# A change to a kernel

A Trainium2 kernel in Tile for eight cores. Each change is traced through the code before it is run; then its result is given, and at the end why.

## The inputs

From the reference program:

~~~python
D_MODEL = 2048
BATCH = 1
SEQ = 256
DEPTH = 2
N_A_LAYERS = DEPTH // 2
N_B_LAYERS = DEPTH - N_A_LAYERS
EPS = 1e-6
GLA_HEADS = 4
GLA_KEY_DIM = D_MODEL // 2
GLA_VAL_DIM = D_MODEL
GLA_HEAD_K = GLA_KEY_DIM // GLA_HEADS
GLA_HEAD_V = GLA_VAL_DIM // GLA_HEADS
GLA_GATE_RANK = 16
GLA_GATE_NORMALIZER = 16.0
GLA_CHUNK = 64
MOBA_HEADS = 16
MOBA_HEAD_DIM = D_MODEL // MOBA_HEADS
MOBA_BLOCK = 256
MOBA_TOPK = 3
MOBA_Q_CHUNK = 32
REL_BUCKETS = 32
REL_MAX_DISTANCE = 128
FFN_HIDDEN = ((8 * D_MODEL // 3 + 255) // 256) * 256
CONV_WIDTH = 3
kernel_name = "yoco_gla_moba_convffn_t5bias"
_drawn_inputs = setup_float32
def setup_float32(seed: int = 0) -> dict:
    key = jax.random.key(0)
    ks = jax.random.split(key, 21)
    f32 = jnp.float32
    def nrm(k, shape, scale):
        return jax.random.normal(k, shape, f32) * scale
    def gain(k, shape):
        return 1.0 + 0.02 * jax.random.normal(k, shape, f32)
    D, KD, VD, R = D_MODEL, GLA_KEY_DIM, GLA_VAL_DIM, GLA_GATE_RANK
    HD = MOBA_HEADS * MOBA_HEAD_DIM
    F = FFN_HIDDEN
    return {
        "x": nrm(ks[0], (BATCH, SEQ, D), 1.0),
        "gla_norm": gain(ks[1], (N_A_LAYERS, D)),
        "gla_w_in": nrm(ks[2], (N_A_LAYERS, D, 2 * KD + 2 * VD), D ** -0.5),
        "gla_gk_w1": nrm(ks[3], (N_A_LAYERS, D, R), D ** -0.5),
        "gla_gk_w2": nrm(ks[4], (N_A_LAYERS, R, KD), R ** -0.5),
        "gla_gk_b": nrm(ks[5], (N_A_LAYERS, KD), 0.1),
        "gla_o_norm": gain(ks[6], (N_A_LAYERS, GLA_HEAD_V)),
        "gla_w_out": nrm(ks[7], (N_A_LAYERS, VD, D), VD ** -0.5),
        "kv_norm": gain(ks[8], (D,)),
        "kv_w": nrm(ks[9], (D, 2 * HD), D ** -0.5),
        "k_norm_w": gain(ks[10], (MOBA_HEAD_DIM,)),
        "moba_norm": gain(ks[11], (N_B_LAYERS, D)),
        "moba_w_q": nrm(ks[12], (N_B_LAYERS, D, HD), D ** -0.5),
        "moba_q_norm": gain(ks[13], (N_B_LAYERS, MOBA_HEAD_DIM)),
        "moba_w_out": nrm(ks[14], (N_B_LAYERS, HD, D), HD ** -0.5),
        "rel_bias": nrm(ks[15], (REL_BUCKETS, MOBA_HEADS), 0.2),
        "ffn_norm": gain(ks[16], (DEPTH, D)),
        "ffn_w_up": nrm(ks[17], (DEPTH, D, 2 * F), D ** -0.5),
        "ffn_conv_w": nrm(ks[18], (DEPTH, CONV_WIDTH, 2 * F), CONV_WIDTH ** -0.5),
        "ffn_conv_b": nrm(ks[19], (DEPTH, 2 * F), 0.02),
        "ffn_w_down": nrm(ks[20], (DEPTH, F, D), F ** -0.5),
    }
def setup_float32(seed=0):
    import zlib
    import numpy as np
    out = dict(_drawn_inputs(seed))
    spreads = {}
    factors = {'gla_o_norm': 4.389,
     'kv_norm': 8.0,
     'k_norm_w': 8.0,
     'moba_norm': 8.0,
     'moba_q_norm': 8.0,
     'ffn_norm': 3.051,
     'ffn_conv_b': 3.02,
     'rel_bias': 3.101}
    for name, (base, spread) in spreads.items():
        noise = np.random.default_rng([zlib.crc32(name.encode()), seed]).standard_normal(out[name].shape)
        drawn = base * np.exp(spread * noise) if base else spread * noise
        out[name] = __import__('jax').numpy.asarray(drawn.astype(out[name].dtype))
    for name, factor in factors.items():
        out[name] = (out[name] * factor).astype(out[name].dtype)
    return out
def setup_inputs():
    return {k: jnp.asarray(v).astype(jnp.bfloat16) for k, v in setup_float32(0).items()}
~~~

## The kernel

This version passes the check below. Parts that the changes do not touch are left out, as marked.

~~~python
import math
import ml_dtypes
import numpy as np
import concourse.bass as bass
from concourse import mybir
ACT = mybir.ActivationFunctionType
ALU = mybir.AluOpType
AX = mybir.AxisListType
BF = mybir.dt.bfloat16
F32 = mybir.dt.float32
HF = mybir.dt.float16
G8 = [list(range(8))]
C8 = ("core_a", "core_b", "hbm")
EPS = 1e-6
H = 128
FH = 704
def input_shard_spec():
    return {
        "gla_gk_w2": (None, None, ("core_a", "core_b")),
        "gla_gk_b": (None, ("core_a", "core_b")),
        "gla_o_norm": (None, "hbm"),
        "gla_w_out": (None, None, C8),
# ... lines 23 to 43 left out
def kernel(tc, ins, outs):
    nc = tc.nc
    out = outs[0]
    mm = nc.tensor.matmul
    V, S, P = nc.vector, nc.scalar, nc.gpsimd
    oh_d = nc.inline_tensor(_bucket_table(), name="oh_tab")
# ... lines 50 to 54 left out
    with ExitStack() as st:
        cst = st.enter_context(tc.sbuf_pool(name="cst", bufs=1))
        wp = st.enter_context(tc.sbuf_pool(name="wp", bufs=1))
        wk = st.enter_context(tc.sbuf_pool(name="wk", bufs=2))
        rcv = st.enter_context(tc.sbuf_pool(name="rcv", bufs=1))
        ps = st.enter_context(tc.psum_pool(name="ps", bufs=1))
        drp = st.enter_context(tc.tile_pool(name="drp", bufs=1, space=bass.MemoryType.DRAM))
        st.enter_context(tc.manual_schedule())
        oall = [rcv.tile([128, 8, 2, H], HF, name=f"oall{i}") for i in range(2)]
        hall = [rcv.tile([128, 8, 2, H], HF, name=f"hall{i}") for i in range(2)]
        o5 = [rcv.tile([128, 8, 2, H], HF, name=f"o5{i}") for i in range(2)]
        hid1 = [rcv.tile([128, 8, 3, H], HF, name=f"hid1{i}") for i in range(2)]
        hid2 = [rcv.tile([128, 8, 3, H], HF, name=f"hid2{i}") for i in range(2)]
# ... lines 68 to 70 left out
        ssr = [rcv.tile([128, 8, 1], F32, name=f"ssr{i}") for i in range(8)]
        idf = cst.tile([128, 128], F32, name="idf")
        P.memset(idf[:], 1.0)
        P.affine_select(out=idf[:], in_=idf[:], pattern=[[1, 128]], compare_op=ALU.is_equal, fill=0.0, base=0, channel_multiplier=-1)
        idb = cst.tile([128, 128], BF, name="idb")
        V.tensor_copy(idb[:], idf[:])
        idh = cst.tile([128, 128], HF, name="idh")
        V.tensor_copy(idh[:], idf[:])
        x = ins["x"]
        xb = wp.tile([128, 5, 2048], BF, name="xb", tag="wd")
        xt = [xb[:, i, :] for i in range(2)]
        xw = [xb[:, 2 + i, :].bitcast(HF).rearrange("p (j t) -> p j t", j=16) for i in range(2)]
        w1 = cst.tile([128, 16, 16], BF, name="w1")
        gnorm = cst.tile([128, 16], BF, name="gnorm")
        nc.sync.dma_start(out=xt[0], in_=x[0, 0:H, :])
        nc.scalar.dma_start(out=xt[1], in_=x[0, H:2 * H, :])
        for i in range(2):
            if i == 0:
                nc.scalar.dma_start(out=gnorm[:], in_=ins["gla_norm"][0, :].rearrange("(p j) -> p j", p=128))
                nc.scalar.dma_start(out=w1[:], in_=ins["gla_gk_w1"][0, :, :].rearrange("(p j) r -> p j r", p=128))
        pid = nc.sync.partition_id()
        head = nc.sync.snap(pid // 2)
        w2 = cst.tile([17, 256], BF, name="w2")
        nc.scalar.dma_start(out=w2[0:16, :], in_=ins["gla_gk_w2"][0, :, :])
        nc.scalar.dma_start(out=w2[16:17, :], in_=ins["gla_gk_b"][0:1, :])
        warm = cst.tile([1, 1], F32, name="warm")
        V.memset(warm[:], 0.0)
        S.activation(warm[:], warm[:], ACT.Exp)
        shared = [t[:] for t in (*oall, *hall, *o5, *hid1, *hid2, *ssr)]
        cc = st.enter_context(tc.collective(replica_groups=G8, shared_outs=shared, sems=32))
        sems = list(cc.sems)
        def bcast(dst, src, a2a=False):
            s = sems.pop(0)
            if a2a:
                n = cc.remote_dma_broadcast_einops(dst, src, remote_sem=s, rearrange="R p S f -> S p R f")
            else:
                n = cc.remote_dma_broadcast_einops(dst, src, remote_sem=s, repeat="R p f -> S p R f")
            cc.wait_inc(s, n, acquire=[dst])
        def w8(nm):
            return wp.tile([128, 16, 256], BF, name=nm, tag="w8", bufs=5)
        wi = ins["gla_w_in"]
        def load_in(nm, off):
            t = w8(nm)
            nc.sync.dma_start(out=t[:], in_=wi[0, :, bass.ds(off, 256)].rearrange("(p j) c -> p j c", p=128))
            return t
        wv = wp.tile([128, 16, 272], BF, name="wv", tag="up01")
        for kh in range(2):
            js = slice(kh * 8, kh * 8 + 8)
            nc.sync.dma_start(out=wv[:, js, 0:256], in_=wi[0, :, bass.ds(pid * 256 + 2048, 256)].rearrange("(p j) c -> p j c", p=128)[:, js, :])
        wq = load_in("wq", head * 256)
        wkk = load_in("wkk", head * 256 + 1024)
        wg = load_in("wg", pid * 256 + 4096)
        vec = cst.tile([12, 128], BF, name="vec")
        relb = cst.tile([33, 2], BF, name="relb")
        V.memset(relb[:], 1.0)
        oht = cst.tile([33, 384], BF, name="oht")
        pmask = cst.tile([128, 8], F32, name="pmask")
        nc.sync.dma_start(out=pmask[:], in_=pm_d[bass.ds(pid, 1), :].partition_broadcast(128))
        xs = cst.tile([128, 2, 256], BF, name="xs")
        nc.sync.dma_start(out=xs[:], in_=x[0, :, bass.ds(pid * 256, 256)].rearrange("(i p) c -> p i c", p=128))
        cvw = cst.tile([16, FH], BF, name="cvw")
        for au in range(2):
            cs = bass.ds(pid * FH + au * 8 * FH, FH)
            nc.sync.dma_start(out=cvw[au * 8:au * 8 + 6, :], in_=ins["ffn_conv_w"][:, :, cs].rearrange("l t c -> (l t) c"))
            nc.sync.dma_start(out=cvw[au * 8 + 6:au * 8 + 8, :], in_=ins["ffn_conv_b"][:, cs])
        def gate(d, g):
            if g is not None:
                tc.add_manual_dep(d.ins, g.ins.name, mybir.DependencyInfo(mybir.DependencyClass.Sync, mybir.DependencyReason.DATA), reason="pace")
        def load_w8(nm, src, g=None):
            t = w8(nm)
            d = nc.sync.dma_start(out=t[:], in_=src.rearrange("(k p) c -> p k c", p=128))
            gate(d, g)
            return t
        CW = (384, 320)
        def up_tiles(L):
            return {(au, ci): wp.tile([128, 16, 384 if (au, ci) != (1, 1) else 320], BF, name=f"up{L}{au}{ci}", tag=f"up{au}{ci}")
                    for ci in range(2) for au in range(2)}
        def up_piece(L, up, n, g=None):
            ci, au, kh = n // 4, (n // 2) % 2, n % 2
            w = CW[ci]
            src = ins["ffn_w_up"][L, kh * 1024:(kh + 1) * 1024, bass.ds(pid * FH + (au * 8 * FH + ci * 384), w)]
            d = nc.sync.dma_start(out=up[au, ci][:, kh * 8:(kh + 1) * 8, 0:w], in_=src.rearrange("(k p) c -> p k c", p=128))
            gate(d, g)
        def load_down(L, g=None):
            if L == 0:
                t = wp.tile([128, 5, 2048], BF, name="wd0", tag="wd")
                th = th0
                wsrc = ins["ffn_w_down"]
                for j in range(5):
                    d = nc.sync.dma_start(out=t[:, j, :], in_=wsrc[0, bass.ds(pid * FH + j * 128, 128), :])
                    gate(d, g)
                nc.sync.dma_start(out=th[64:128, :], in_=wsrc[0, bass.ds(pid * FH + 640, 64), :])
                return t, th
            t = wp.tile([128, 8, 5, 256], BF, name=f"wd{L}", tag="wd")
            th = wp.tile([128, 8, 256], BF, name=f"wdh{L}", tag="wdh")
            cs = bass.ds(pid * 256, 256)
            for c in range(8):
                d = nc.sync.dma_start(out=t[:, c, :, :], in_=ins["ffn_w_down"][L, c * FH:c * FH + 640, cs].rearrange("(j p) n -> p j n", p=128))
                gate(d, g)
            d = nc.sync.dma_start(out=th[64:128, :, :], in_=ins["ffn_w_down"][L, :, cs].rearrange("(c r) n -> r c n", r=FH)[640:704, :, :])
            return t, th
        onf = cst.tile([128, 128], F32, name="onf")
        V.memset(onf[:], 1.0)
        onb = cst.tile([128, 128], BF, name="onb")
        V.memset(onb[:], 1.0)
        nhalf = cst.tile([128, 1], F32, name="nhalf")
        V.memset(nhalf[:], -0.5)
        th0 = wp.tile([128, 2048], BF, name="wdh0", tag="wdh")
        V.memset(th0[0:64, :], 0.0)
        smask = cst.tile([128, 4, 64], F32, name="smask")
# ... lines 181 to 183 left out
        for i in range(2):
            t = cst.tile([17, 128], HF, name=f"tsb{i}")
            V.memset(t[:], 1.0)
            tsb.append(t)
        def mmt(shape, dt=F32, nm="mm"):
            return ps.tile(shape, dt, name=nm, tag="mm", bufs=5)
        def smt(shape, dt=F32, nm="sm"):
            return ps.tile(shape, dt, name=nm, tag="sm", bufs=3)
        def bc2(ap, n):
            return ap.unsqueeze(1).to_broadcast([128, n, ap.shape[-1]])
        def bcast_col(col, nm):
            dg = wk.tile([128, 128], F32, name="dg", tag="dg")
            V.tensor_scalar(dg[:], idf[:], col, None, ALU.mult)
            p = smt([128, 128], nm="bcp")
            mm(p[:], onf[:], dg[:], start=True, stop=True)
            return p
# ... lines 200 to 203 left out
        cw = cst.tile([128, 6, 16], F32, name="cw")
        h = cst.tile([128, 2, 256], F32, name="h")
        rtok = []
        for i in range(2):
            ss = wk.tile([128, 1], F32, name="xss")
            S.activation(xb[:, 4, :], xt[i], ACT.Square, accum_out=ss[:])
            for b in range(2):
                pt = ps.tile([128, 8, 128], BF, name="ptr", tag="mm", bufs=5)
                xv = xt[i].rearrange("t (p j) -> t p j", j=16)
                for j in range(8):
                    nc.tensor.transpose(pt[:, j, :], xv[:, :, b * 8 + j], idb[:])
                V.tensor_tensor(xw[i][:, b * 8:(b + 1) * 8, :], pt[:], gnorm[:, b * 8:(b + 1) * 8].unsqueeze(2).to_broadcast([128, 8, 128]), ALU.mult)
            ms = wk.tile([128, 1], F32, name="xms")
            P.tensor_scalar(ms[:], ss[:], 1.0 / 2048, EPS, ALU.mult, ALU.add)
            rs = cst.tile([128, 1], F32, name=f"xrs{i}")
            P.tensor_tensor(rs[:], ms[:], nhalf[:], ALU.pow)
            rtok.append(rs)
        for r0, r1, ap in ((0, 2, ins["gla_o_norm"][0, :]), (6, 8, ins["ffn_norm"][0, :]), (2, 4, ins["kv_norm"][:]),
                           (4, 6, ins["moba_norm"][0, :]), (8, 10, ins["ffn_norm"][1, :]), (10, 11, ins["k_norm_w"][:]),
                           (11, 12, ins["moba_q_norm"][0, :])):
            P.dma_start(out=vec[r0:r1, :], in_=ap.rearrange("(m p) -> m p", p=128))
        P.dma_start(out=relb[0:32, :], in_=ins["rel_bias"][:, :])
        P.dma_start(out=oht[:], in_=oh_d[:, :])
        vt = []
        tkt = []
        for i in range(2):
            p = mmt([128, 272], nm="pv")
            for j in range(16):
                mm(p[:], xw[i][:, j, :], wv[:, j, :], start=(j == 0), stop=(j == 15))
            v = cst.tile([128, 256], HF, name=f"vt{i}", tag=f"gv{i}")
            S.activation(v[:], p[:, 0:256], ACT.Copy, scale=rtok[i][:])
            vt.append(v)
            t = wk.tile([128, 16], HF, name="tkt")
            V.tensor_scalar(t[:], p[:, 256:272], rtok[i][:], None, ALU.mult)
            tkt.append(t)
        def t_tok(i):
            pt = smt([16, 128], HF, nm="tps")
            nc.tensor.transpose(pt[:], tkt[i][:], idh[:])
            V.tensor_copy(tsb[i][0:16, :], pt[:])
        t_tok(0)
        def proj_T(w, i, nm, mid=None):
            p = mmt([128, 2, 128], nm=nm)
            for m in range(2):
                for j in range(16):
                    mm(p[:, m, :], w[:, j, m * 128:(m + 1) * 128], xw[i][:, j, :], start=(j == 0), stop=(j == 15))
                if mid is not None and m == 0:
                    mid()
            return p
        gke = []
        pgs = []
        def gk_start(i):
            pg = smt([128, 2, 128], nm="gkp")
            for m in range(2):
                mm(pg[:, m, :], w2[:, m * 128:(m + 1) * 128], tsb[i][:], start=True, stop=True)
            e = wk.tile([128, 256], F32, name="gke", tag="s0")
            pgf = pg[:].rearrange("p m t -> p (m t)")
            S.activation(e[:], pgf, ACT.Abs)
            S.activation(e[:], e[:], ACT.Exp, scale=-1.0)
            gke.append(e)
            pgs.append(pgf)
        def gk_mid():
            t_tok(1)
            gk_start(0)
        pqs = [proj_T(wq, 0, "pq", gk_mid)]
        gk_start(1)
        rbc = []
        for i in range(2):
            bp = bcast_col(rtok[i][:], "rb")
            rb = cst.tile([128, 128], F32, name=f"rbc{i}", tag=f"gr{i}")
            V.tensor_copy(rb[:], bp[:])
            rbc.append(rb)
        pqs.append(proj_T(wq, 1, "pq"))
        for i in range(2):
            S.activation(gke[i][:], gke[i][:], ACT.Ln, bias=1.0)
        fq, fi, fe, dch = [], [], [], []
        for i in range(2):
            ls = wk.tile([128, 256], F32, name="gkls", tag="s1")
            V.scalar_tensor_tensor(ls[:], pgs[i], 0.0, gke[i][:], ALU.min, ALU.subtract)
            b = wk.tile([128, 4, 64], F32, name="gkb", tag="s2")
            V.tensor_tensor_scan(b[:].rearrange("p c t -> p (c t)"), smask[:].rearrange("p c t -> p (c t)"), ls[:], 0.0, ALU.mult, ALU.add)
            d = wk.tile([128, 4, 64], F32, name="gkd", tag="s3")
            V.tensor_tensor(d[:], b[:, :, 63:64].to_broadcast([128, 4, 64]), b[:], ALU.subtract)
            eb = wk.tile([128, 2, 128], F32, name=f"eb{i}", tag="s5")
            S.activation(eb[:].rearrange("p m (c t) -> p (m c) t", c=2), b[:], ACT.Exp, scale=1.0 / 16)
            en = wk.tile([128, 2, 128], F32, name=f"en{i}", tag="s6")
            S.activation(en[:].rearrange("p m (c t) -> p (m c) t", c=2), b[:], ACT.Exp, scale=-1.0 / 16)
            ee = wk.tile([128, 2, 128], F32, name=f"ee{i}", tag="s7")
            S.activation(ee[:].rearrange("p m (c t) -> p (m c) t", c=2), d[:], ACT.Exp, scale=1.0 / 16)
            dc = cst.tile([128, 2, 2], F32, name=f"dc{i}")
            V.tensor_copy(dc[:], eb[:].rearrange("p m (c t) -> p m c t", c=2)[:, :, :, 63])
            rb2 = bc2(rbc[i][:], 2)
            V.scalar_tensor_tensor(eb[:], eb[:], 1.0 / 16, rb2, ALU.mult, ALU.mult)
            P.tensor_tensor(en[:], en[:], rb2, ALU.mult)
            P.tensor_tensor(ee[:], ee[:], rb2, ALU.mult)
            fq.append(eb)
            fi.append(en)
            fe.append(ee)
            dch.append(dc)
        qd, KA, KB = [], [], []
        KE = cst.tile([128, 2, 128], F32, name="KE", tag="g0")
        QX = cst.tile([128, 2, 128], F32, name="QX", tag="g1")
        for i in range(2):
            pq = pqs[i]
            q = cst.tile([128, 2, 128], F32, name=f"qd{i}")
            V.tensor_tensor(q[:], pq[:], fq[i][:], ALU.mult)
            qd.append(q)
            if i == 1:
                P.tensor_copy(QX[:, :, 0:64], q[:, :, 0:64])
                P.tensor_tensor(QX[:, :, 64:128], q[:, :, 64:128], dch[1][:, :, 0:1].to_broadcast([128, 2, 64]), ALU.mult)
        for i in range(2):
            pk = proj_T(wkk, i, "pk")
            ka = cst.tile([128, 2, 128], F32, name=f"KA{i}", tag=f"ga{i}")
            kb = cst.tile([128, 2, 128], F32, name=f"KB{i}")
            V.memset(ka[:, :, 64:128], 0.0)
            V.tensor_tensor(ka[:, :, 0:64], pk[:, :, 0:64], fi[i][:, :, 0:64], ALU.mult)
            V.tensor_tensor(kb[:, :, 64:128], pk[:, :, 64:128], fi[i][:, :, 64:128], ALU.mult)
            V.tensor_tensor(kb[:, :, 0:64], pk[:, :, 0:64], fe[i][:, :, 0:64], ALU.mult)
            if i == 0:
                V.tensor_tensor(KE[:, :, 64:128], pk[:, :, 64:128], fe[i][:, :, 64:128], ALU.mult)
                P.tensor_tensor(KE[:, :, 0:64], kb[:, :, 0:64], dch[0][:, :, 1:2].to_broadcast([128, 2, 64]), ALU.mult)
            KA.append(ka)
            KB.append(kb)
        vecs = cst.tile([128, 12], F32, name="vecs")
        qnw = cst.tile([128, 1], F32, name="qnw")
        onw = cst.tile([128, 2], F32, name="onw")
        def small_vecs():
            pvv = smt([128, 12], BF, nm="pvec")
            nc.tensor.transpose(pvv[:], vec[:], idb[0:12, 0:12])
            V.tensor_copy(vecs[:], pvv[:])
            V.tensor_scalar(qnw[:], vecs[:, 11:12], 128.0 ** -0.5, None, ALU.mult)
            V.tensor_scalar(onw[:], vecs[:, 0:2], 0.5, None, ALU.mult)
            for i in range(2):
                pxs = smt([128, 2, 128], BF, nm="pxs")
                for m in range(2):
                    nc.tensor.transpose(pxs[:, m, :], xs[:, i, m * 128:(m + 1) * 128], idb[:])
                V.tensor_copy(h[:, :, i * H:(i + 1) * H], pxs[:])
        bias = cst.tile([128, 2, 256], BF, name="bias")
        skew = cst.tile([128, 2, 384], BF, name="skew", tag="ga0")
        def build_bias():
            rbl = cst.tile([33, 2, 128], BF, name="rbl")
            V.tensor_copy(rbl[:], relb[:].unsqueeze(2).to_broadcast([33, 2, 128]))
            for hd in range(2):
                pb = smt([128, 384], nm="pb")
                mm(pb[:], rbl[:, hd, :], oht[:], start=True, stop=True)
                V.tensor_copy(skew[:, hd, :], pb[:])
        def load_bias():
            scr = drp.tile([2, 128 * 384], BF, name="scr")
            nc.sync.dma_start(out=scr[:, :].rearrange("h (q j) -> q h j", j=384), in_=skew[:])
            nc.sync.dma_start(out=bias[:], in_=scr[:, 127:127 + 128 * 383].rearrange("h (q j) -> q h j", j=383)[:, :, 0:256])
        def conv_params():
            pcw = smt([128, 6, 16], BF, nm="pcw")
            for j in range(5):
                nc.tensor.transpose(pcw[:, j, :], cvw[:, j * 128:(j + 1) * 128], idb[0:16, 0:16])
            pcw2 = smt([128, 2, 16], BF, nm="pcw2")
            nc.tensor.transpose(pcw2[:, 0, :], cvw[:, 576:704], idb[0:16, 0:16])
            nc.tensor.transpose(pcw2[0:64, 1, :], cvw[:, 640:704], idb[0:16, 0:16])
            V.tensor_copy(cw[:, 0:5, 0:8], pcw[:, 0:5, 0:8])
            V.tensor_scalar(cw[:, 0:5, 8:16], pcw[:, 0:5, 8:16], 0.5, None, ALU.mult)
            V.tensor_copy(cw[0:64, 5, 0:8], pcw2[0:64, 1, 0:8])
            V.tensor_scalar(cw[64:128, 5, 0:8], pcw2[64:128, 0, 8:16], 0.5, None, ALU.mult)
        def gla_scores(i, mid=None):
            p = mmt([128, 2, 128], nm="pS")
            for j in range(2):
                mm(p[:, 0, 0:64], KA[i][:, j, :], qd[i][:, j, 0:64], start=(j == 0), stop=(j == 1))
            for j in range(2):
                mm(p[:, 0, 64:128], KB[i][:, j, :], qd[i][:, j, 64:128], start=(j == 0), stop=(j == 1))
            a = cst.tile([128, 128], HF, name=f"att{i}")
            S.copy(a[:], p[:, 0, :])
            P.affine_select(out=a[:], in_=a[:], pattern=[[1, 128]], compare_op=ALU.is_ge, fill=0.0, base=0, channel_multiplier=-1)
            ax = None
            if mid is not None:
                mid()
            if i == 1:
                for j in range(2):
                    mm(p[:, 1, :], KE[:, j, :], QX[:, j, :], start=(j == 0), stop=(j == 1))
                ax = cst.tile([128, 128], HF, name="attx")
                S.copy(ax[:], p[:, 1, :])
            return a, ax
        def gla_out(i, a, ax):
            p = mmt([128, 2, 128], nm="pO")
            for m in range(2):
                if i == 1:
                    mm(p[:, m, :], vt[0][:, m * 128:(m + 1) * 128], ax[:], start=True, stop=False)
                mm(p[:, m, :], vt[i][:, m * 128:(m + 1) * 128], a[:], start=(i == 0), stop=True)
            sq = wk.tile([128, 2, 128], BF, name="osq", tag="s3")
            S.activation(sq[:], p[:], ACT.Square)
            return p, sq
        def col_sum(sq, nm):
            p = smt([128, 1], nm="cs")
            for m in range(2):
                mm(p[:], sq[:, m, :], onb[:, 0:1], start=(m == 0), stop=(m == 1))
            r = wk.tile([128, 1], F32, name="csr")
            d = V.tensor_copy(r[:], p[:])
            return r, d
        ssi = [0]
        def send_ss(rd):
            r, _ = rd
            t = ssr[ssi[0]]
            ssi[0] += 1
            bcast(t[:], r[:])
            return t
        def proj_g(pgt, i, m):
            for j in range(16):
                mm(pgt[:, m, :], wg[:, j, m * 128:(m + 1) * 128], xw[i][:, j, :], start=(j == 0), stop=(j == 15))
        def gla_gate(pgt, p, i):
            g = wk.tile([128, 2, 128], F32, name="gg", tag="s0")
            V.tensor_tensor(g[:], pgt[:], bc2(rbc[i][:], 2), ALU.mult)
            e = wk.tile([128, 2, 128], F32, name="ge", tag="s1")
            S.activation(e[:], g[:], ACT.Tanh, scale=0.5)
            V.scalar_tensor_tensor(e[:], e[:], 1.0, g[:], ALU.add, ALU.mult)
            o = wk.tile([128, 2, 128], F32, name="og", tag="s4")
            for m in range(2):
                V.scalar_tensor_tensor(o[:, m, :], e[:, m, :], onw[:, m:m + 1], p[:, m, :], ALU.mult, ALU.mult)
            return o
        def gla_rstd(sr):
            tmp = wk.tile([128, 8], F32, name="ptmp")
            V.tensor_tensor(tmp[:], sr[:].rearrange("p r o -> p (r o)"), pmask[:], ALU.mult)
            s1 = wk.tile([128, 1], F32, name="ps1")
            V.reduce_sum(s1[:], tmp[:], AX.X)
            V.tensor_scalar(s1[:], s1[:], 1.0 / 512, EPS, ALU.mult, ALU.add)
            P.tensor_tensor(s1[:], s1[:], nhalf[:], ALU.pow)
            return s1
        def gla_send(s1, o, i):
            bp = bcast_col(s1[:], "ob")
            pl = wk.tile([128, 2, 128], HF, name="opl", tag="s7")
            d = V.tensor_tensor(pl[:], o[:], bc2(bp[:], 2), ALU.mult)
            bcast(oall[i][:].rearrange("p c m t -> p c (m t)"), pl[:].rearrange("p m t -> p (m t)"))
            return d
        pgA = mmt([128, 2, 128], nm="pgt")
        proj_g(pgA, 0, 0)
        small_vecs()
        conv_params()
        aA, _ = gla_scores(0)
        proj_g(pgA, 0, 1)
        pA, sqA = gla_out(0, aA, None)
        oA = gla_gate(pgA, pA, 0)
        cA = []
        def mid_a():
            cA.append(col_sum(sqA, "o"))
            cA.append(send_ss(cA[0]))
        aB, axB = gla_scores(1, mid_a)
        rA, srA = cA
        pgB = mmt([128, 2, 128], nm="pgt")
        proj_g(pgB, 1, 0)
        pB, sqB = gla_out(1, aB, axB)
        s1A = gla_rstd(srA)
        dA = gla_send(s1A, oA, 0)
        proj_g(pgB, 1, 1)
        rB = col_sum(sqB, "o")
        srB = send_ss(rB)
        oB = gla_gate(pgB, pB, 1)
        s1B = gla_rstd(srB)
        dB = gla_send(s1B, oB, 1)
        wo = load_w8("wo", ins["gla_w_out"][0, :, :])
        up0 = up_tiles(0)
        for n in range(4):
            up_piece(0, up0, n)
        up_piece(0, up0, 4, rA[1])
        up_piece(0, up0, 5, rB[1])
        up_piece(0, up0, 6, dB)
        def resid_send(p, i, sends):
            sl = slice(i * H, (i + 1) * H)
            V.tensor_tensor(h[:, :, sl], p, h[:, :, sl], ALU.add)
            first = None
            for n, (dst, vi) in enumerate(sends):
                pl = wk.tile([128, 2, 128], HF, name="hpl", tag="s6" if n == 0 else "s5")
                S.activation(pl[:, 0, :], h[:, 0, sl], ACT.Copy, scale=vecs[:, vi:vi + 1])
                d = V.tensor_scalar(pl[:, 1, :], h[:, 1, sl], vecs[:, vi + 1:vi + 2], None, ALU.mult)
                first = first or d
                bcast(dst[:].rearrange("p c m t -> p c (m t)"), pl[:].rearrange("p m t -> p (m t)"))
            sq = wk.tile([128, 2, 128], BF, name="hsq", tag="s7")
            S.activation(sq[:], h[:, :, sl], ACT.Square)
            return sq, d
        def out_proj(w, src, i, nm, mid=None):
            p = mmt([128, 2, 128], nm=nm)
            for m in range(2):
                for k in range(16):
                    mm(p[:, m, :], w[:, k, m * 128:(m + 1) * 128], src[i][:, k // 2, k % 2, :], start=(k == 0), stop=(k == 15))
                if mid is not None and m == 0:
                    mid()
            return p
        def tok_stat(ssx):
            s1 = wk.tile([128, 1], F32, name="ts1", bufs=4)
            V.reduce_sum(s1[:], ssx[:].rearrange("p r o -> p (r o)"), AX.X)
            V.tensor_scalar(s1[:], s1[:], 1.0 / 2048, EPS, ALU.mult, ALU.add)
            return s1
        def tok_rstd(ms):
            rs = wk.tile([128, 1], F32, name="trs", bufs=4)
            P.tensor_tensor(rs[:], ms[:], nhalf[:], ALU.pow)
            return rs
# ... lines 494 to 497 left out
        def ss_a():
            ssx[0] = send_ss(col_sum(sqa, "h"))
        pb_ = out_proj(wo, oall, 1, "pwo", ss_a)
        sqb, gB = resid_send(pb_[:], 1, [(hall[1], 6)])
        hbuf = cst.tile([128, 11, 2 + 256], HF, name="hbuf")
        V.memset(hbuf[:, :, 0:2], 0.0)
        class Up:
            def __init__(self, L, i, up, send):
                self.L, self.i, self.up, self.send = L, i, up, send
                self.rb = wk.tile([128, 128], F32, name="frb", tag="frb")
                self.pay = [wk.tile([128, 3, 128], HF, name=f"hp{k}", tag=f"s{4 + k}") for k in range(2)]
                self.lo = 2 + i * H
                self.pend = None
                self.last = None
                self.ps = {}
            def stats(self):
                rs = tok_rstd(tok_stat(ssx[self.i]))
                bp = bcast_col(rs[:], "fb")
                S.copy(self.rb[:], bp[:])
            def wcol(self, j, au, t):
                L = self.L
                if j == 5:
                    au = 0
                c = au * 8 + (L * 3 + t if t < 3 else 6 + L)
                return cw[:, j, c:c + 1]
            def mm(self, j, hook=None):
                i, up = self.i, self.up
                p = mmt([128, 2, 128], nm="pup")
                ci, o = j // 3, (j % 3) * 128
                na = 2 if j < 5 else 1
                for au in range(na):
                    w = 128
                    for k in range(16):
                        mm(p[:, au, :], up[au, ci][:, k, o:o + w], hall[i][:, k // 2, k % 2, :], start=(k == 0), stop=(k == 15))
                    if hook is not None and au == 0:
                        hook()
                self.ps[j] = p
            def ew(self, j):
# ... lines 536 to 538 left out
                acc = wk.tile([128, 2, 128], F32, name="acc", tag=f"s{j % 2}")
# ... lines 540 to 543 left out
                if na == 2:
                    u0 = wk.tile([128, 128], F32, name="u0", tag="s7")
# ... lines 546 to 553 left out
                si = wk.tile([128, 2, 128], F32, name="si", tag="s2")
# ... lines 555 to 578 left out
        def ss_b():
            csb.append(col_sum(sqb, "h"))
            ssx[1] = send_ss(csb[-1])
            if len(csb) == 1:
                up_piece(0, up0, 7, csb[0][1])
                load_bias()
        def run_up(seq):
            prev = None
            for u, j, hook in seq:
                u.mm(j, hook)
                if prev is not None:
                    prev[0].ew(prev[1])
                prev = (u, j)
            prev[0].ew(prev[1])
        def uh_copy():
            V.tensor_copy(up0[0, 1][:, :, 320:384], up0[1, 1][:, :, 256:320])
        def stats_a():
            uA.stats()
            lw["wd"] = load_down(0)
            lw["kvk"] = load_w8("wkvk", ins["kv_w"][:, bass.ds(pid * 256, 256)])
            lw["kvv"] = load_w8("wkvv", ins["kv_w"][:, bass.ds(pid * 256 + 2048, 256)])
            lw["qq"] = load_w8("wqq", ins["moba_w_q"][0, :, :])
            lw["mo"] = load_w8("wmo", ins["moba_w_out"][0, :, :])
# ... lines 602 to 626 left out
        def sum8(i):
            p = mmt([128, 2, 128], nm="ps8")
            for r in range(8):
                mm(p[:].rearrange("p m t -> p (m t)"), idh[:], dnr[i][:, r, :], start=(r == 0), stop=(r == 7))
            return p
# ... lines 632 to 635 left out
        def hookD():
            p = sum8(0)
            st2[0] = resid_send(p[:], 0, [(hall[0], 2), (oall[0], 4)])
        kB = down0(uB, 1, hookD)
        ssx[0] = send_ss(col_sum(st2[0][0], "h"))
        kn = cst.tile([128, 2, 256], HF, name="kn", tag="g0")
# ... lines 642 to 645 left out
        def pr(p, o, w, src, i):
            for k in range(16):
                mm(p[:], src[i][:, k // 2, k % 2, :], w[:, k, :], start=(k == 0), stop=(k == 15))
        def stat(i):
            ms = tok_stat(ssx[i])
            rsx[i] = tok_rstd(ms)
            etx[i] = wk.tile([128, 1], F32, name="et")
            V.tensor_scalar(etx[i][:], ms[:], EPS, None, ALU.mult)
        def pvm(i):
            pv = mmt([128, 256], nm="pmv")
            pr(pv, 0, wkvv, hall, i)
            v = cst.tile([128, 256], HF, name=f"vm{i}", tag=f"gv{i}")
            S.activation(v[:], pv[:], ACT.Copy, scale=rsx[i][:])
            vm[i] = v
        def squares(p, o):
            ss = wk.tile([128, 2], F32, name=f"qss{o}")
            sq = wk.tile([128, 128], BF, name="qsq", tag="s0")
            for a in range(2):
                S.activation(sq[:], p[:, a * 128:(a + 1) * 128], ACT.Square, accum_out=ss[:, a:a + 1])
            return ss
        def norm(i, p, o, ss):
            V.tensor_scalar(ss[:], ss[:], 1.0 / 128, etx[i][:], ALU.mult, ALU.add)
            P.tensor_tensor(ss[:], ss[:], nhalf[:].to_broadcast([128, 2]), ALU.pow)
            y = wk.tile([128, 2, 128], HF, name="qy", tag="s5" if o else "s6")
            V.tensor_tensor(y[:], p[:].rearrange("p (a f) -> p a f", a=2), ss[:].unsqueeze(2).to_broadcast([128, 2, 128]), ALU.mult)
            return y
        def norm_T(i, y, isk):
            pt = smt([128, 2, 128], HF, nm="qkT")
            for a in range(2):
                nc.tensor.transpose(pt[:, a, :], y[:, a, :], idh[:])
            if isk:
                V.tensor_scalar(kn[:, :, i * H:(i + 1) * H], pt[:], vecs[:, 10:11], None, ALU.mult)
            else:
                qn[i] = cst.tile([128, 2, 128], HF, name=f"qn{i}", tag=f"gr{i}")
                V.tensor_scalar(qn[i][:], pt[:], qnw[:], None, ALU.mult)
        def scores(i):
            ns = 128 * (i + 1)
            p = mmt([128, 2, ns], nm="psc")
            nm = wk.tile([128, 2], F32, name="nmx")
            pe = wk.tile([128, 2, 256], BF, name="pe", tag="s2")
            sm = wk.tile([128, 2], F32, name="psum")
            for hd in range(2):
                mm(p[:, hd, :], qn[i][:, hd, :], kn[:, hd, 0:ns], start=True, stop=False)
                mm(p[:, hd, :], idb[:], bias[:, hd, 256 - ns:256], start=False, stop=True)
                V.tensor_reduce(nm[:, hd:hd + 1], p[:, hd, :], AX.X, ALU.max, negate=True)
                S.activation(pe[:, hd, 0:ns], p[:, hd, :], ACT.Exp, bias=nm[:, hd:hd + 1], accum_out=sm[:, hd:hd + 1])
            return pe, sm
        def soft_T(i, pesm):
            pe, sm = pesm
            ns = 128 * (i + 1)
            ptt = smt([128, 2, 2, 128], BF, nm="ptt")
            pts = wk.tile([128, 2, 2, 128], BF, name="pts", tag="s3")
            for hd in range(2):
                V.reciprocal(sm[:, hd:hd + 1], sm[:, hd:hd + 1])
                V.tensor_scalar(pe[:, hd, 0:ns], pe[:, hd, 0:ns], sm[:, hd:hd + 1], None, ALU.mult)
                for s in range(i + 1):
                    nc.tensor.transpose(ptt[:, hd, s, :], pe[:, hd, s * 128:(s + 1) * 128], idb[:])
                S.copy(pts[:, hd, 0:i + 1, :], ptt[:, hd, 0:i + 1, :])
            return pts
        def attn_out(i, pts):
            po = mmt([128, 2, 128], nm="pmo")
            for hd in range(2):
                for s in range(i + 1):
                    mm(po[:, hd, :], vm[s][:, hd * 128:(hd + 1) * 128], pts[:, hd, s, :], start=(s == 0), stop=(s == i))
            pl = wk.tile([128, 2, 128], HF, name="mopl", tag="s4")
            d = V.tensor_copy(pl[:], po[:])
            bcast(o5[i][:].rearrange("p c m t -> p c (m t)"), pl[:].rearrange("p m t -> p (m t)"))
            return d
        pkA = mmt([128, 256], nm="pk")
        pr(pkA, 256, wkvk, hall, 0)
        ksA = squares(pkA, 256)
# ... lines 717 to 719 left out
        kyA = norm(0, pkA, 256, ksA)
        pqA = mmt([128, 256], nm="pq")
        pr(pqA, 0, wqq, oall, 0)
        qsA = squares(pqA, 0)
        cs1 = col_sum(st2[1][0], "h")
        ssx[1] = send_ss(cs1)
        up_piece(1, up1, 4, cs1[1])
        up_piece(1, up1, 5, cs1[1])
# ... lines 728 to 758 left out
        def h3_tok():
            for i in range(2):
                pt = smt([128, 256], nm="h3p")
                for m in range(2):
                    nc.tensor.transpose(pt[:, m * 128:(m + 1) * 128], h[:, m, i * H:(i + 1) * H], idf[:])
                S.copy(h3t[:, i, :], pt[:])
        def uh_copy1():
            V.tensor_copy(up1[0, 1][:, :, 320:384], up1[1, 1][:, :, 256:320])
# ... lines 767 to 769 left out
        for i in range(2):
            fo = o5[i][:].bitcast(BF).rearrange("p c m t -> p (c m t)")
            for q in range(2):
# ... lines 773 to 784 left out
                ob = wk.tile([128, w], BF, name="ob", tag="s4")
# ... lines 786 to 790 left out
~~~

## The check

Each version is built for the chip and then run in the instruction-level simulator with its race detector on. The run must end, and the outputs must be finite and agree with the reference within bounds. A version can fail by a data race, a semaphore race, a deadlock, NaN or inf, wrong values, a read of memory that it has not written, or a refusal by the build. The simulator fills memory that was never written with NaN and refuses most reads of bytes that still belong to an earlier tile. Tile gives a tile its slot at its first write; tiles of one tag take their slots in the order in which the code first writes them, while other ready work may be reordered; a deadlock over slots is found when the kernel is built. The race detector takes semaphore waits and drains, with what follows from them, as order. Queue order serves between TensorE's matmuls and transposes, except in the row-tile case below; on another engine it does not order a compute instruction's write after an earlier compute instruction's read, whatever the distance. It also counts as data races, when nothing orders them, two engines on one PSUM bank and 32-partition quadrant, reads included; two matmuls from different row tiles of one tiling mode into one bank and quadrant; and two Pool instructions in which different Q7 cores both read or both write the same 16 partitions, the cores being counted from each operand's start partition. A wait on an engine's compute instruction covers its earlier compute instructions. Most reads of SBUF or PSUM bytes last written under another tensor's name are refused, padding included.

## Change 1, to the kernel above

~~~diff
--- before.py
+++ after.py
@@ -79,6 +79,7 @@
         x = ins["x"]
         xb = wp.tile([128, 5, 2048], BF, name="xb", tag="wd")
         xt = [xb[:, i, :] for i in range(2)]
+        xwa = xb[:, 2:4, :].bitcast(HF).rearrange("p i (j t) -> p i j t", j=16)
         xw = [xb[:, 2 + i, :].bitcast(HF).rearrange("p (j t) -> p j t", j=16) for i in range(2)]
         w1 = cst.tile([128, 16, 16], BF, name="w1")
         gnorm = cst.tile([128, 16], BF, name="gnorm")
@@ -93,9 +94,7 @@
         w2 = cst.tile([17, 256], BF, name="w2")
         nc.scalar.dma_start(out=w2[0:16, :], in_=ins["gla_gk_w2"][0, :, :])
         nc.scalar.dma_start(out=w2[16:17, :], in_=ins["gla_gk_b"][0:1, :])
-        warm = cst.tile([1, 1], F32, name="warm")
-        V.memset(warm[:], 0.0)
-        S.activation(warm[:], warm[:], ACT.Exp)
+        S.preload_act_table_set("natural_log_exp_and_others")
         shared = [t[:] for t in (*oall, *hall, *o5, *hid1, *hid2, *ssr)]
         cc = st.enter_context(tc.collective(replica_groups=G8, shared_outs=shared, sems=32))
         sems = list(cc.sems)
@@ -128,7 +127,7 @@
         nc.sync.dma_start(out=pmask[:], in_=pm_d[bass.ds(pid, 1), :].partition_broadcast(128))
         xs = cst.tile([128, 2, 256], BF, name="xs")
         nc.sync.dma_start(out=xs[:], in_=x[0, :, bass.ds(pid * 256, 256)].rearrange("(i p) c -> p i c", p=128))
-        cvw = cst.tile([16, FH], BF, name="cvw")
+        cvw = cst.tile([16, FH], BF, name="cvw", tag="cvw")
         for au in range(2):
             cs = bass.ds(pid * FH + au * 8 * FH, FH)
             nc.sync.dma_start(out=cvw[au * 8:au * 8 + 6, :], in_=ins["ffn_conv_w"][:, :, cs].rearrange("l t c -> (l t) c"))
@@ -240,17 +239,19 @@
             pt = smt([16, 128], HF, nm="tps")
             nc.tensor.transpose(pt[:], tkt[i][:], idh[:])
             V.tensor_copy(tsb[i][0:16, :], pt[:])
+        pbc = smt([128, 2, 128], nm="rb")
+        for i in range(2):
+            dg = wk.tile([128, 128], F32, name="dg", tag="dg")
+            V.tensor_scalar(dg[:], idf[:], rtok[i][:], None, ALU.mult)
+            mm(pbc[:, i, :], onf[:], dg[:], start=True, stop=True)
+        rbc = cst.tile([128, 2, 128], F32, name="rbc")
         t_tok(0)
-        def proj_T(w, i, nm, mid=None):
-            p = mmt([128, 2, 128], nm=nm)
-            for m in range(2):
-                for j in range(16):
-                    mm(p[:, m, :], w[:, j, m * 128:(m + 1) * 128], xw[i][:, j, :], start=(j == 0), stop=(j == 15))
-                if mid is not None and m == 0:
-                    mid()
-            return p
-        gke = []
-        pgs = []
+        t_tok(1)
+        V.tensor_copy(rbc[:], pbc[:])
+        def proj_T(p, w, m, j0=0, j1=16):
+            for j in range(j0, j1):
+                mm(p[:, m, :, :], w[:, j, m * 128:(m + 1) * 128], xwa[:, :, j, :], start=(j == 0), stop=(j == 15))
+        pgs, gke = [], []
         def gk_start(i):
             pg = smt([128, 2, 128], nm="gkp")
             for m in range(2):
@@ -259,23 +260,23 @@
             pgf = pg[:].rearrange("p m t -> p (m t)")
             S.activation(e[:], pgf, ACT.Abs)
             S.activation(e[:], e[:], ACT.Exp, scale=-1.0)
+            S.activation(e[:], e[:], ACT.Ln, bias=1.0)
             gke.append(e)
             pgs.append(pgf)
-        def gk_mid():
-            t_tok(1)
-            gk_start(0)
-        pqs = [proj_T(wq, 0, "pq", gk_mid)]
+        pq = mmt([128, 2, 2, 128], nm="pq")
+        proj_T(pq, wq, 0, 0, 4)
+        gk_start(0)
+        proj_T(pq, wq, 0, 4, 8)
         gk_start(1)
-        rbc = []
-        for i in range(2):
-            bp = bcast_col(rtok[i][:], "rb")
-            rb = cst.tile([128, 128], F32, name=f"rbc{i}", tag=f"gr{i}")
-            V.tensor_copy(rb[:], bp[:])
-            rbc.append(rb)
-        pqs.append(proj_T(wq, 1, "pq"))
-        for i in range(2):
-            S.activation(gke[i][:], gke[i][:], ACT.Ln, bias=1.0)
-        fq, fi, fe, dch = [], [], [], []
+        proj_T(pq, wq, 0, 8, 16)
+        proj_T(pq, wq, 1)
+        pk = mmt([128, 2, 2, 128], nm="pk")
+        proj_T(pk, wkk, 0)
+        proj_T(pk, wkk, 1)
+        fqd = cst.tile([128, 2, 2, 2, 128], F32, name="fqd", tag="hb")
+        fq = fqd[:, 0]
+        fi, fe, dch = [], [], []
+        bs = []
         for i in range(2):
             ls = wk.tile([128, 256], F32, name="gkls", tag="s1")
             V.scalar_tensor_tensor(ls[:], pgs[i], 0.0, gke[i][:], ALU.min, ALU.subtract)
@@ -283,6 +284,9 @@
             V.tensor_tensor_scan(b[:].rearrange("p c t -> p (c t)"), smask[:].rearrange("p c t -> p (c t)"), ls[:], 0.0, ALU.mult, ALU.add)
             d = wk.tile([128, 4, 64], F32, name="gkd", tag="s3")
             V.tensor_tensor(d[:], b[:, :, 63:64].to_broadcast([128, 4, 64]), b[:], ALU.subtract)
+            bs.append((b, d))
+        for i in range(2):
+            b, d = bs[i]
             eb = wk.tile([128, 2, 128], F32, name=f"eb{i}", tag="s5")
             S.activation(eb[:].rearrange("p m (c t) -> p (m c) t", c=2), b[:], ACT.Exp, scale=1.0 / 16)
             en = wk.tile([128, 2, 128], F32, name=f"en{i}", tag="s6")
@@ -290,36 +294,34 @@
             ee = wk.tile([128, 2, 128], F32, name=f"ee{i}", tag="s7")
             S.activation(ee[:].rearrange("p m (c t) -> p (m c) t", c=2), d[:], ACT.Exp, scale=1.0 / 16)
             dc = cst.tile([128, 2, 2], F32, name=f"dc{i}")
+            rb2 = bc2(rbc[:, i, :], 2)
+            V.scalar_tensor_tensor(fq[:, :, i, :], eb[:], 1.0 / 16, rb2, ALU.mult, ALU.mult)
             V.tensor_copy(dc[:], eb[:].rearrange("p m (c t) -> p m c t", c=2)[:, :, :, 63])
-            rb2 = bc2(rbc[i][:], 2)
-            V.scalar_tensor_tensor(eb[:], eb[:], 1.0 / 16, rb2, ALU.mult, ALU.mult)
             P.tensor_tensor(en[:], en[:], rb2, ALU.mult)
             P.tensor_tensor(ee[:], ee[:], rb2, ALU.mult)
-            fq.append(eb)
             fi.append(en)
             fe.append(ee)
             dch.append(dc)
+        S.preload_act_table(ACT.Tanh)
         qd, KA, KB = [], [], []
         KE = cst.tile([128, 2, 128], F32, name="KE", tag="g0")
         QX = cst.tile([128, 2, 128], F32, name="QX", tag="g1")
-        for i in range(2):
-            pq = pqs[i]
-            q = cst.tile([128, 2, 128], F32, name=f"qd{i}")
-            V.tensor_tensor(q[:], pq[:], fq[i][:], ALU.mult)
-            qd.append(q)
-            if i == 1:
-                P.tensor_copy(QX[:, :, 0:64], q[:, :, 0:64])
-                P.tensor_tensor(QX[:, :, 64:128], q[:, :, 64:128], dch[1][:, :, 0:1].to_broadcast([128, 2, 64]), ALU.mult)
-        for i in range(2):
-            pk = proj_T(wkk, i, "pk")
-            ka = cst.tile([128, 2, 128], F32, name=f"KA{i}", tag=f"ga{i}")
-            kb = cst.tile([128, 2, 128], F32, name=f"KB{i}")
+        qda = fqd[:, 1]
+        V.tensor_tensor(qda, pq[:], fq, ALU.mult)
+        qd = [qda[:, :, i, :] for i in range(2)]
+        P.tensor_copy(QX[:, :, 0:64], qd[1][:, :, 0:64])
+        P.tensor_tensor(QX[:, :, 64:128], qd[1][:, :, 64:128], dch[1][:, :, 0:1].to_broadcast([128, 2, 64]), ALU.mult)
+        kab = cst.tile([128, 4, 2, 128], F32, name="kab", tag="kab")
+        for i in range(2):
+            pki = pk[:, :, i, :]
+            ka = kab[:, 2 * i]
+            kb = kab[:, 2 * i + 1]
             V.memset(ka[:, :, 64:128], 0.0)
-            V.tensor_tensor(ka[:, :, 0:64], pk[:, :, 0:64], fi[i][:, :, 0:64], ALU.mult)
-            V.tensor_tensor(kb[:, :, 64:128], pk[:, :, 64:128], fi[i][:, :, 64:128], ALU.mult)
-            V.tensor_tensor(kb[:, :, 0:64], pk[:, :, 0:64], fe[i][:, :, 0:64], ALU.mult)
+            V.tensor_tensor(ka[:, :, 0:64], pki[:, :, 0:64], fi[i][:, :, 0:64], ALU.mult)
+            V.tensor_tensor(kb[:, :, 64:128], pki[:, :, 64:128], fi[i][:, :, 64:128], ALU.mult)
+            V.tensor_tensor(kb[:, :, 0:64], pki[:, :, 0:64], fe[i][:, :, 0:64], ALU.mult)
             if i == 0:
-                V.tensor_tensor(KE[:, :, 64:128], pk[:, :, 64:128], fe[i][:, :, 64:128], ALU.mult)
+                V.tensor_tensor(KE[:, :, 64:128], pki[:, :, 64:128], fe[i][:, :, 64:128], ALU.mult)
                 P.tensor_tensor(KE[:, :, 0:64], kb[:, :, 0:64], dch[0][:, :, 1:2].to_broadcast([128, 2, 64]), ALU.mult)
             KA.append(ka)
             KB.append(kb)
@@ -337,9 +339,10 @@
                 for m in range(2):
                     nc.tensor.transpose(pxs[:, m, :], xs[:, i, m * 128:(m + 1) * 128], idb[:])
                 V.tensor_copy(h[:, :, i * H:(i + 1) * H], pxs[:])
-        bias = cst.tile([128, 2, 256], BF, name="bias")
-        skew = cst.tile([128, 2, 384], BF, name="skew", tag="ga0")
+        sk = []
         def build_bias():
+            skew = cst.tile([128, 2, 384], BF, name="skew", tag="cvw")
+            sk.append(skew)
             rbl = cst.tile([33, 2, 128], BF, name="rbl")
             V.tensor_copy(rbl[:], relb[:].unsqueeze(2).to_broadcast([33, 2, 128]))
             for hd in range(2):
@@ -347,8 +350,10 @@
                 mm(pb[:], rbl[:, hd, :], oht[:], start=True, stop=True)
                 V.tensor_copy(skew[:, hd, :], pb[:])
         def load_bias():
+            bias = cst.tile([128, 2, 256], BF, name="bias", tag="g1")
+            sk.append(bias)
             scr = drp.tile([2, 128 * 384], BF, name="scr")
-            nc.sync.dma_start(out=scr[:, :].rearrange("h (q j) -> q h j", j=384), in_=skew[:])
+            nc.sync.dma_start(out=scr[:, :].rearrange("h (q j) -> q h j", j=384), in_=sk[0][:])
             nc.sync.dma_start(out=bias[:], in_=scr[:, 127:127 + 128 * 383].rearrange("h (q j) -> q h j", j=383)[:, :, 0:256])
         def conv_params():
             pcw = smt([128, 6, 16], BF, nm="pcw")
@@ -402,12 +407,9 @@
             ssi[0] += 1
             bcast(t[:], r[:])
             return t
-        def proj_g(pgt, i, m):
-            for j in range(16):
-                mm(pgt[:, m, :], wg[:, j, m * 128:(m + 1) * 128], xw[i][:, j, :], start=(j == 0), stop=(j == 15))
-        def gla_gate(pgt, p, i):
+        def gla_gate(p, i):
             g = wk.tile([128, 2, 128], F32, name="gg", tag="s0")
-            V.tensor_tensor(g[:], pgt[:], bc2(rbc[i][:], 2), ALU.mult)
+            V.tensor_tensor(g[:], pgt[:, :, i, :], bc2(rbc[:, i, :], 2), ALU.mult)
             e = wk.tile([128, 2, 128], F32, name="ge", tag="s1")
             S.activation(e[:], g[:], ACT.Tanh, scale=0.5)
             V.scalar_tensor_tensor(e[:], e[:], 1.0, g[:], ALU.add, ALU.mult)
@@ -429,38 +431,31 @@
             d = V.tensor_tensor(pl[:], o[:], bc2(bp[:], 2), ALU.mult)
             bcast(oall[i][:].rearrange("p c m t -> p c (m t)"), pl[:].rearrange("p m t -> p (m t)"))
             return d
-        pgA = mmt([128, 2, 128], nm="pgt")
-        proj_g(pgA, 0, 0)
+        pgt = mmt([128, 2, 2, 128], nm="pgt")
+        proj_T(pgt, wg, 0)
         small_vecs()
         conv_params()
         aA, _ = gla_scores(0)
-        proj_g(pgA, 0, 1)
+        aB, axB = gla_scores(1)
+        proj_T(pgt, wg, 1, 0, 8)
         pA, sqA = gla_out(0, aA, None)
-        oA = gla_gate(pgA, pA, 0)
-        cA = []
-        def mid_a():
-            cA.append(col_sum(sqA, "o"))
-            cA.append(send_ss(cA[0]))
-        aB, axB = gla_scores(1, mid_a)
-        rA, srA = cA
-        pgB = mmt([128, 2, 128], nm="pgt")
-        proj_g(pgB, 1, 0)
+        proj_T(pgt, wg, 1, 8, 12)
+        rA = col_sum(sqA, "o")
+        srA = send_ss(rA)
         pB, sqB = gla_out(1, aB, axB)
+        proj_T(pgt, wg, 1, 12, 16)
+        rB = col_sum(sqB, "o")
+        srB = send_ss(rB)
+        oA = gla_gate(pA, 0)
         s1A = gla_rstd(srA)
         dA = gla_send(s1A, oA, 0)
-        proj_g(pgB, 1, 1)
-        rB = col_sum(sqB, "o")
-        srB = send_ss(rB)
-        oB = gla_gate(pgB, pB, 1)
+        oB = gla_gate(pB, 1)
         s1B = gla_rstd(srB)
         dB = gla_send(s1B, oB, 1)
         wo = load_w8("wo", ins["gla_w_out"][0, :, :])
         up0 = up_tiles(0)
-        for n in range(4):
-            up_piece(0, up0, n)
-        up_piece(0, up0, 4, rA[1])
-        up_piece(0, up0, 5, rB[1])
-        up_piece(0, up0, 6, dB)
+        for n, g in enumerate((None, None, rB[1], dA, dB, dB, dB)):
+            up_piece(0, up0, n, g)
         def resid_send(p, i, sends):
             sl = slice(i * H, (i + 1) * H)
             V.tensor_tensor(h[:, :, sl], p, h[:, :, sl], ALU.add)
@@ -499,7 +494,7 @@
             ssx[0] = send_ss(col_sum(sqa, "h"))
         pb_ = out_proj(wo, oall, 1, "pwo", ss_a)
         sqb, gB = resid_send(pb_[:], 1, [(hall[1], 6)])
-        hbuf = cst.tile([128, 11, 2 + 256], HF, name="hbuf")
+        hbuf = cst.tile([128, 11, 2 + 256], HF, name="hbuf", tag="hb")
         V.memset(hbuf[:, :, 0:2], 0.0)
         class Up:
             def __init__(self, L, i, up, send):
@@ -686,7 +681,7 @@
             sm = wk.tile([128, 2], F32, name="psum")
             for hd in range(2):
                 mm(p[:, hd, :], qn[i][:, hd, :], kn[:, hd, 0:ns], start=True, stop=False)
-                mm(p[:, hd, :], idb[:], bias[:, hd, 256 - ns:256], start=False, stop=True)
+                mm(p[:, hd, :], idb[:], sk[1][:, hd, 256 - ns:256], start=False, stop=True)
                 V.tensor_reduce(nm[:, hd:hd + 1], p[:, hd, :], AX.X, ALU.max, negate=True)
                 S.activation(pe[:, hd, 0:ns], p[:, hd, :], ACT.Exp, bias=nm[:, hd:hd + 1], accum_out=sm[:, hd:hd + 1])
             return pe, sm
~~~

### Trace

1. The diff, hunk by hunk:
 - `xwa`: one fp16 view over `xb[:, 2:4, :]`, indexed p, i, j, t.
 - `warm` goes; two ACT table preloads appear.
 - `cvw` gets tag `cvw`.
 - `pbc` (tag `sm`) replaces two `bcast_col` results; `rbc` becomes one tile.
 - `proj_T` takes a tile, m and a j range; `pq`, `pk`, `pgt` become [128,2,2,128] in tag `mm`.
 - Ln moves into `gk_start`.
 - `fqd` (tag `hb`, shared with `hbuf`) holds `fq` and `qda`; `kab` holds KA and KB.
 - `skew` moves to tag `cvw`, `bias` to tag `g1`, reached through `sk`.
 - The scores, gate and sends are reordered; the `up_piece` gates change.

2. `xwa`. Rows 2 and 3 of `xb` hold 2048 two-byte elements each, so j=16 and t=128. `xwa[:, i, j, :]` starts at 2048i + 128j past row 2, the same bytes as `xw[i][:, j, :]`. The V multiplies write all 16 j for both i, in b=0 and b=1. Dim 0 remains the partition and the i step of 2048 elements stays in the row. Same tile, same name, all written.

3. `pq` in PSUM: 2·2·128 fp32 is 512 words, exactly one 2 KiB bank. A matmul writes `p[:, m, :, :]`, 256 columns. For m=0 the calls cover j 0-3, 4-7, 8-15, with start only at j=0 and stop only at j=15. Does m=1's start destroy m=0? The Trainium skill (PSUM) says first_mm clears bits over the bank but not data, and m=0 is complete by then. `gk_start` matmuls between the pieces go to `sm` banks. `pk` runs m=0 fully, then m=1. `pgt` runs m=0 fully, then m=1 as 0-8, 8-12, 12-16, with only other tiles' matmuls in between. No two groups are open in one bank.

4. `mm` slots, five. First writes: four `ptr`, `pv0`, `pv1`, `pq`, `pk`, `pgt`, `pS0`, `pS1`, `pO0`, `pO1`, `pwo`. `pv1` needs the first `ptr`; `pq`, `pk`, `pgt` need the other three, all read by V before. `pS0` and `pS1` need `pv0`, `pv1`, consumed by the `vt` and `tkt` reads. `pO0` needs `pq`, released by `V.tensor_tensor(qda, pq[:], fq, ALU.mult)`; `pO1` needs `pk`, last read in the KA/KB loop. Both are earlier in the code. `pwo` can take the slot of `pS0`, whose last read, `S.copy(a[:], p[:, 0, :])`, is earlier. No cycle.

5. `sm` slots, three: `pbc`, `tps0`, `tps1`, `gkp0`, `gkp1`, `pvec`, `pxs0`, `pxs1`. `gkp0` needs the first `tsb` copy, which precedes it. `gkp1` needs the second `tsb` copy, and `pvec` needs `V.tensor_copy(rbc[:], pbc[:])`. `pxs0` and `pxs1` need the V reads of `pgs`, issued in the `ls` loop before `small_vecs`. V's order dg0, dg1, tsb0, tsb1, rbc agrees with PE's order. In `pbc` both matmuls are start and stop, on disjoint columns. Closed.

6. Gate values. `gk_start` does Abs, Exp, then Ln on the same `e`; `ls` reads `pgs[i]` and `gke[i]`. ACT and V both read the `gkp` bank, but `ls` waits on Ln, which follows Abs on ACT, so the reads are ordered. `gkb` and `gkd` now live across two loops: two of each in two buffers. `eb`, `en`, `ee` are two each under s5, s6, s7. All fit.

7. `fq`. The new line writes `fq[:, :, i, :]` = eb/16·rbc and leaves `eb` unscaled, so is `dc` still right? `V.tensor_copy(dc[:], eb[:]...)` afterwards reads unscaled exp values, as the old copy did before scaling. `fq` is ordered m, i, t, matching `pq`; both i are written before `qda`. `qda` has one PSUM and one SBUF input. `qd[1]` feeds QX with `dch[1]`, unchanged in value.

8. `kab`. Slots 0 to 3 are KA0, KB0, KA1, KB1. KA gets 0:64 by product and 64:128 by memset; KB gets both halves. `pki = pk[:, :, i, :]` is m by t, as before. KE's halves come from V and Pool for i=0. Every byte read by `gla_scores` is written.

9. `gla_scores(1)` now has no `mid` between `S.copy(a[:], p[:, 0, :])` and the matmuls into `p[:, 1, :]`, the same bank. Is this an unordered PE write against an ACT read? Tile tracks the two accesses by bank within one tensor and serializes engines, so the matmul waits for the copy. The start there leaves already copied data alone. No collision remains.

10. `pO` banks: ACT Square and V's `og` read `pA`. `og` depends on `e`, which follows Tanh on ACT, queued after Square of the same tile; the wait covers it. For B, Square B also precedes Tanh B. The V read of `pgt` follows every `pgt` matmul, since `proj_T(pgt, wg, 1, 12, 16)` precedes `oA`.

11. Shared tags. `fqd` is 4096 bytes against `hbuf` at 11·258·2 = 5676. `hbuf` is first written by `V.memset(hbuf[:, :, 0:2], 0.0)`, after the `pwo` code; the last `fqd` readers are `gla_scores` matmuls and the Pool QX ops, earlier. Later `hbuf` values depend on up-projection results, hence on those matmuls. The lines of `ew` that fill `hbuf` are partly left out, but they are unchanged, and unwritten bytes there were NaN before.

12. `skew` in tag `cvw`: 1536 bytes against 1408. `cvw` must be finished first: could `build_bias` run before `conv_params`? The printed run from its definition to line 493 calls `conv_params()` and never `build_bias()`, so the call comes later. `load_bias` reads `sk[0]`, so `build_bias` precedes it, as the old `skew` data flow required. All 128 partitions are rewritten. `sk[1]` is then `bias`.

13. `bias` in tag `g1`: 1024 bytes, QX likewise 1024. QX is read last in `gla_scores(1)`; `bias` is written by one DMA in `ss_b`. An omitted tile using tag `g1` in between cannot be excluded and is not guessed at. Space falls: two `qd` tiles and `bias` go, while `rbc` costs 1024.

14. Sends. Every core now sends ssA, ssB, oA, oB in that order; each takes its own semaphore by pop, and `ssr` indices 0 and 1 follow suit. `csr` has two buffers. A wait for ssA needs only the peers' earlier sends. The gates `rB[1]`, `dA`, `dB` are V instructions created before the DMAs and needing none of those pieces. `up01` is freed by `wv`'s last matmul.

15. Table preloads. The Trainium skill (ScalarE) names `natural_log_exp_and_others` as holding exp and ln, with cheap functions in every set, and says the back end places loads where needed. Tanh is preloaded after the last Exp of that loop. The preload calls touch no tensor.

16. Forecast: no fault followed from the printed lines. The riskiest new access is `hbuf` over `fqd`, closed by the memset's place after all `fqd` readers; next is `skew` over `cvw`, closed by `conv_params()` coming first. The remaining doubt lies in omitted uses of tag `g1` and the builder's handling of the preloads. A pass is expected.

Verdict before the run: it passes the check (chance of passing: 80 in 100).

### Result

The version passed the check.

## Why change 1 passed

A near version was refused by the build:

~~~text
ValueError: Not enough space for pool "rcv" with 48.25 kb per partition, max_allocated=0 in MemoryType.SB. There was 47.21875 kb per partition left
Pool allocated at kernel.py:70
~~~

From that version to this one (the hunks that bear on the fault; one other is left out):

~~~diff
--- before.py
+++ after.py
@@ -128,5 +128,5 @@
         xs = cst.tile([128, 2, 256], BF, name="xs")
         nc.sync.dma_start(out=xs[:], in_=x[0, :, bass.ds(pid * 256, 256)].rearrange("(i p) c -> p i c", p=128))
-        cvw = cst.tile([16, FH], BF, name="cvw")
+        cvw = cst.tile([16, FH], BF, name="cvw", tag="cvw")
         for au in range(2):
             cs = bass.ds(pid * FH + au * 8 * FH, FH)
@@ -274,5 +274,6 @@
         proj_T(pk, wkk, 0)
         proj_T(pk, wkk, 1)
-        fq = cst.tile([128, 2, 2, 128], F32, name="fq")
+        fqd = cst.tile([128, 2, 2, 2, 128], F32, name="fqd", tag="hb")
+        fq = fqd[:, 0]
         fi, fe, dch = [], [], []
         bs = []
@@ -306,13 +307,14 @@
         KE = cst.tile([128, 2, 128], F32, name="KE", tag="g0")
         QX = cst.tile([128, 2, 128], F32, name="QX", tag="g1")
-        qda = cst.tile([128, 2, 2, 128], F32, name="qd")
-        V.tensor_tensor(qda[:], pq[:], fq[:], ALU.mult)
+        qda = fqd[:, 1]
+        V.tensor_tensor(qda, pq[:], fq, ALU.mult)
         qd = [qda[:, :, i, :] for i in range(2)]
         P.tensor_copy(QX[:, :, 0:64], qd[1][:, :, 0:64])
         P.tensor_tensor(QX[:, :, 64:128], qd[1][:, :, 64:128], dch[1][:, :, 0:1].to_broadcast([128, 2, 64]), ALU.mult)
+        kab = cst.tile([128, 4, 2, 128], F32, name="kab", tag="kab")
         for i in range(2):
             pki = pk[:, :, i, :]
-            ka = cst.tile([128, 2, 128], F32, name=f"KA{i}", tag=f"ga{i}")
-            kb = cst.tile([128, 2, 128], F32, name=f"KB{i}")
+            ka = kab[:, 2 * i]
+            kb = kab[:, 2 * i + 1]
             V.memset(ka[:, :, 64:128], 0.0)
             V.tensor_tensor(ka[:, :, 0:64], pki[:, :, 0:64], fi[i][:, :, 0:64], ALU.mult)
@@ -338,7 +340,8 @@
                     nc.tensor.transpose(pxs[:, m, :], xs[:, i, m * 128:(m + 1) * 128], idb[:])
                 V.tensor_copy(h[:, :, i * H:(i + 1) * H], pxs[:])
-        bias = cst.tile([128, 2, 256], BF, name="bias")
-        skew = cst.tile([128, 2, 384], BF, name="skew", tag="ga0")
+        sk = []
         def build_bias():
+            skew = cst.tile([128, 2, 384], BF, name="skew", tag="cvw")
+            sk.append(skew)
             rbl = cst.tile([33, 2, 128], BF, name="rbl")
             V.tensor_copy(rbl[:], relb[:].unsqueeze(2).to_broadcast([33, 2, 128]))
@@ -348,6 +351,8 @@
                 V.tensor_copy(skew[:, hd, :], pb[:])
         def load_bias():
+            bias = cst.tile([128, 2, 256], BF, name="bias", tag="g1")
+            sk.append(bias)
             scr = drp.tile([2, 128 * 384], BF, name="scr")
-            nc.sync.dma_start(out=scr[:, :].rearrange("h (q j) -> q h j", j=384), in_=skew[:])
+            nc.sync.dma_start(out=scr[:, :].rearrange("h (q j) -> q h j", j=384), in_=sk[0][:])
             nc.sync.dma_start(out=bias[:], in_=scr[:, 127:127 + 128 * 383].rearrange("h (q j) -> q h j", j=383)[:, :, 0:256])
         def conv_params():
@@ -490,5 +495,5 @@
         pb_ = out_proj(wo, oall, 1, "pwo", ss_a)
         sqb, gB = resid_send(pb_[:], 1, [(hall[1], 6)])
-        hbuf = cst.tile([128, 11, 2 + 256], HF, name="hbuf")
+        hbuf = cst.tile([128, 11, 2 + 256], HF, name="hbuf", tag="hb")
         V.memset(hbuf[:, :, 0:2], 0.0)
         class Up:
~~~

The easiest place to break was SBUF space. The message gives the rule: `rcv` needs 48.25 kb per partition and 47.21875 was left, 1.03125 kb or 1056 bytes short. The pool is not the cause. Its printed tiles make 48.25 kb exactly (49152 bytes in `oall`, `hall`, `o5`, `hid1`, `hid2`, plus 256 in `ssr`), and the differing lines leave them alone.

The near version gave `fq` and `qda` 2048 bytes each of their own, and `bias` 1024. Here `fqd` (4096) lies in the `hb` slot that `hbuf` (5676) sizes, saving 4096. `bias` moves into QX's `tag="g1"` slot, also 1024, saving 1024. `kab` at 4096 with `cvw` raised from 1408 to 1536 for `skew` replaces 6016 bytes by 5632, saving 384. That is 5504 in the printed lines, over five times the shortfall; left-out tiles could change the sum.

Sharing is sound only if each earlier tile is finished. `hbuf`'s first write, `V.memset(hbuf[:, :, 0:2], 0.0)`, comes after every `fqd` reader in the code. `skew` and `bias` are now created inside `build_bias` and `load_bias`, after `conv_params()` has used `cvw` and `gla_scores(1)` has used QX. The run passed in the simulator; a chip run is not run.

The trace in hindsight. The forecast was right. Steps 11 to 13 decided it: they found the new slot sharing, recounted the tiles (4096 under 5676, 1536 against 1408, 1024 against 1024) and placed the last readers before the new first writes. Step 13 also saw "Space falls", but without a sum; against the kernel before the change the printed lines give 2048 + 1024 + 384 + 32 less and 1024 more, 2464 bytes saved. Step 12 rested on the unprinted call of `build_bias` and step 13 on unprinted users of `g1`. The result settles those doubts for this build and simulator run, as it does the preload doubt of step 16.

To carry over. When a change merges small tiles into larger ones with lifetimes of their own, add up each tag's largest tile times its `bufs` against the space left; where tags are then shared to fit, check that the earlier tile's last reader comes before the later tile's first write.
